# A change to a kernel

A Trainium2 kernel in raw Bass. Each change is traced through the code before it is run; then its result is given, and at the end why.

## The inputs

From the reference program:

~~~python
D_MODEL = 2048
BATCH = 1
SEQ = 256
DEPTH = 1
HEAD_DIM = 128
N_ATT_HEADS = 8
N_KV_GROUPS = 2
HEADS_PER_GROUP = N_ATT_HEADS // N_KV_GROUPS
ATT_WIDTH = N_ATT_HEADS * HEAD_DIM
KV_WIDTH = N_KV_GROUPS * HEAD_DIM
N_CONV_GROUPS = 8
CONV_WIDTH = N_CONV_GROUPS * HEAD_DIM
MIX_WIDTH = ATT_WIDTH + CONV_WIDTH
N_MIX_GROUPS = N_ATT_HEADS + N_CONV_GROUPS
N_BRANCH = 3
CMP_BLOCK = 32
CMP_STRIDE = 16
CMP_HIDDEN = 512
SLC_BLOCK = 64
N_SELECT = 16
WINDOW = 512
Q_BLOCK = 128
CONV_K = 3
PEER_HEADS = 8
N_KEYS = 128
N_EXPERTS = N_KEYS * N_KEYS
PEER_QDIM = 256
PEER_HALF = PEER_QDIM // 2
PEER_TOPK = 16
TOKEN_CHUNK = 128
ALPHA = (2.0 * DEPTH) ** 0.25
BETA = (8.0 * DEPTH) ** -0.25
LN_EPS = 1e-5
RMS_EPS = 1e-6
NEG_INF = -1e30
FORCE_BONUS = 1e4
SPLIT_SIZES = (ATT_WIDTH, KV_WIDTH, KV_WIDTH, KV_WIDTH, KV_WIDTH, KV_WIDTH, KV_WIDTH,
               N_ATT_HEADS * N_BRANCH, CONV_WIDTH, CONV_WIDTH, CONV_WIDTH)
IN_WIDTH = sum(SPLIT_SIZES)
def setup_inputs(seed: int = 0) -> dict:
    key = jax.random.key(seed)
    ks = jax.random.split(key, 24)
    L, D = DEPTH, D_MODEL
    nrm = lambda k, shape, sc: jax.random.normal(k, shape, jnp.float32) * sc
    col_scale = np.concatenate([
        np.ones(ATT_WIDTH), np.ones(KV_WIDTH), np.full(KV_WIDTH, BETA), np.ones(KV_WIDTH),
        np.full(KV_WIDTH, BETA), np.ones(KV_WIDTH), np.full(KV_WIDTH, BETA),
        np.ones(N_ATT_HEADS * N_BRANCH), np.full(CONV_WIDTH, BETA), np.ones(CONV_WIDTH),
        np.ones(CONV_WIDTH)]).astype(np.float32)
    return {
        'x': nrm(ks[0], (BATCH, SEQ, D), 1.0),
        'w_in': nrm(ks[1], (L, D, IN_WIDTH), D ** -0.5) * jnp.asarray(col_scale),
        'cmp_k_pos': nrm(ks[2], (L, CMP_BLOCK, HEAD_DIM), 0.1),
        'cmp_k_w1': nrm(ks[3], (L, CMP_BLOCK * HEAD_DIM, CMP_HIDDEN), (CMP_BLOCK * HEAD_DIM) ** -0.5),
        'cmp_k_b1': nrm(ks[4], (L, CMP_HIDDEN), 0.01),
        'cmp_k_w2': nrm(ks[5], (L, CMP_HIDDEN, HEAD_DIM), CMP_HIDDEN ** -0.5),
        'cmp_v_pos': nrm(ks[6], (L, CMP_BLOCK, HEAD_DIM), 0.1),
        'cmp_v_w1': nrm(ks[7], (L, CMP_BLOCK * HEAD_DIM, CMP_HIDDEN), (CMP_BLOCK * HEAD_DIM) ** -0.5),
        'cmp_v_b1': nrm(ks[8], (L, CMP_HIDDEN), 0.01),
        'cmp_v_w2': nrm(ks[9], (L, CMP_HIDDEN, HEAD_DIM), CMP_HIDDEN ** -0.5),
        'conv_w': nrm(ks[10], (L, CONV_K, CONV_WIDTH), 0.5),
        'head_norm_g': 1.0 + nrm(ks[11], (L, MIX_WIDTH), 0.02),
        'w_out': nrm(ks[12], (L, MIX_WIDTH, D), BETA * MIX_WIDTH ** -0.5),
        'ln1_g': 1.0 + nrm(ks[13], (L, D), 0.02),
        'ln1_b': nrm(ks[14], (L, D), 0.01),
        'w_query': nrm(ks[15], (L, D, PEER_HEADS * PEER_QDIM), D ** -0.5),
        'sub_keys': nrm(ks[16], (L, PEER_HEADS, 2, N_KEYS, PEER_HALF), PEER_HALF ** -0.5),
        'expert_u': nrm(ks[17], (L, N_EXPERTS, D), D ** -0.5),
        'expert_v': nrm(ks[18], (L, N_EXPERTS, D), BETA),
        'ln2_g': 1.0 + nrm(ks[19], (L, D), 0.02),
        'ln2_b': nrm(ks[20], (L, D), 0.01),
    }
def setup_inputs(seed=0):
    import zlib
    import numpy as np
    out = dict(_drawn_inputs(seed))
    spreads = {}
    factors = {'cmp_k_pos': 3.051, 'cmp_k_b1': 31.207, 'cmp_v_b1': 2.96, 'ln2_g': 8.508, 'ln2_b': 16.746}
    for name, (base, spread) in spreads.items():
        noise = np.random.default_rng([zlib.crc32(name.encode()), seed]).standard_normal(out[name].shape)
        drawn = base * np.exp(spread * noise) if base else spread * noise
        out[name] = __import__('jax').numpy.asarray(drawn.astype(out[name].dtype))
    for name, factor in factors.items():
        out[name] = (out[name] * factor).astype(out[name].dtype)
    return out
~~~

## The kernel

This version passes the check below. Parts that the changes do not touch are left out, as marked.

~~~python
import concourse.bass as bass
from concourse import mybir
F32 = mybir.dt.float32
F32R = mybir.dt.float32r
BF16 = mybir.dt.bfloat16
U32 = mybir.dt.uint32
ALU = mybir.AluOpType
ACT = mybir.ActivationFunctionType
AX = mybir.AxisListType
P = 128
D = 2048
SEQ = 256
KC = D // P
HD = 128
NH, NG = 8, 2
# ... lines 16 to 23 left out
NCMP = (SEQ - 32) // 16 + 1
CHID = 512
NKEY = 128
TOPK = 16
# ... lines 28 to 33 stand in the diff
LN_EPS = 1e-5
RMS_EPS = 1e-6
MASKED = 1e30
SLOPES = [2.0 ** (-8.0 * (h + 1) / NH) for h in range(NH)]
S_KV = 0
S_CMP = S_KV + 16
S_GRP = S_CMP + 64
GRP_SLOTS = 80
S_OUT = S_GRP + NG * GRP_SLOTS
S_Q = S_OUT + 64
def build(nc, x, w_in, cmp_k_pos, cmp_k_w1, cmp_k_b1, cmp_k_w2, cmp_v_pos, cmp_v_w1, cmp_v_b1, cmp_v_w2,
# ... lines 45 to 49 left out
    wout_v = w_out[0].rearrange("(k p) c -> p k c", p=P)
    wq_v = w_query[0].rearrange("(k p) c -> p k c", p=P)
# ... lines 52 to 54 left out
    def at(name, shape, dt, offset=None):
        n = 2 if dt is BF16 else 4
        for s in shape[1:]:
            n *= s
        if offset is None:
            offset, top[0] = top[0], top[0] + (n + 31) // 32 * 32
        assert offset + n <= nc.sbuf_usable_end, name
        return nc.alloc_sbuf_tensor_at(name, shape, dt, offset=offset)
    K = 1024
    o_act = top[0]
# ... lines 65 to 68 left out
    o_ring = top[0]
    w_ring = at("w_ring", [P, 4, 8, 256], F32, o_ring)
    oc = o_ring + 16 * K
    top[0] = oc + 128 * K
    xh = at("xh", [P, 2, D], F32, oc + 16 * K)
# ... lines 74 to 76 left out
    def tmp(name, shape, dt=F32):
        n = 4
        for s in shape[1:]:
            n *= s
        t = at(name, shape, dt, pos[0])
        pos[0] += (n + 31) // 32 * 32
        assert pos[0] <= oc + 112 * K, name
        return t
# ... lines 85 to 112 left out
    norm_g = tmp("norm_g", [P, 2, 4])
    kc_g = tmp("kc_g", [P, 16])
# ... lines 115 to 126 stand in the diff
    y_sb = tmp("y_sb", [P, 8, SEQ])
    sq = tmp("sq", [P, 8, SEQ])
# ... lines 129 to 134 left out
    hidT = at("hidT", [P, 2, 4, 32], F32, oc + 44 * K)
    w2 = at("w2", [P, 2, 4, HD], F32, oc + 46 * K)
# ... lines 137 to 147 stand in the diff
        n = 4
        for s in shape[1:]:
# ... lines 150 to 168 left out
    u_dot = at("u_dot", [P, NU, TOPK], F32, oc + 99 * K)
    u_act = at("u_act", [P, NU, TOPK], F32, oc + 100 * K)
    gate = at("gate", [P, NU, TOPK], F32, oc + 101 * K)
    n_max = at("n_max", [P, NU], F32, oc + 102 * K)
    g_sum = at("g_sum", [P, NU], F32, oc + 102 * K + 64)
    g_inv = at("g_inv", [P, NU], F32, oc + 102 * K + 128)
    l2st = at("l2st", [P, 2, 4, 6], F32, oc + 102 * K + 192)
# ... lines 176 to 189 stand in the diff
        tr_done tr_hi tr_lo params_T params_ok gw_hi_ok gw_ready gate_mm gate_sig gate_ok
        blk_raw blk_hi_ok blk_ready hid_mm hid_ready hidT_mm hidT_ok cmp_mm cmp_ok
# ... lines 192 to 198 stand in the diff
    s_w = [nc.alloc_semaphore(f"s_w{i}") for i in range(4)]
    s_x = [nc.alloc_semaphore(f"s_x{i}") for i in range(4)]
    s_w1 = [nc.alloc_semaphore(f"s_w1_{i}") for i in range(4)]
    s_u = [nc.alloc_semaphore(f"s_u{i}") for i in range(RU)]
    s_v = [nc.alloc_semaphore(f"s_v{i}") for i in range(RV)]
    def bview(i, *shape):
        n = 1
        for s in shape:
            n *= s
        names_ = "abc"[:len(shape)]
        if len(shape) == 1:
# ... lines 210 to 215 stand in the diff
    def _(sp):
        def load_w(c, src, after):
            if after is not None:
                sp.wait_ge(S["lo_done"], after)
            for n in range(2):
                sp.dma_start(w_ring[:, c % 4, 4 * n:4 * n + 4, :], src[:, 4 * n:4 * n + 4, :]
                             ).then_inc(s_w[c % 4], 16)
        def load_x(q):
            sp.dma_start(xh[:, :, 512 * q:512 * q + 512], x_v[:, :, 512 * q:512 * q + 512]).then_inc(s_x[q], 16)
        for c in range(4):
# ... lines 226 to 228 left out
            t, hh = divmod(c, 2)
            load_w(c, win_v[:, 8 * hh:8 * hh + 8, KV0 + 256 * t:KV0 + 256 * t + 256], None)
        with sp.Fori(0, NG) as g:
            for t in range(10):
                for hh in range(2):
                    c = 2 * t + hh
                    after = S_GRP + GRP_SLOTS * g + 4 * (c - 3) if c >= 4 else 4 + 4 * c + (S_GRP + GRP_SLOTS - 16) * g
                    if t < 2:
                        sp.wait_ge(S["lo_done"], after)
                        for b in range(2):
                            src = kv_v[t, bass.ds(g, 1), b].rearrange("g p k c -> p k (g c)")
                            sp.dma_start(w_ring[:, c % 4, :, 128 * b:128 * b + 128],
                                         src[:, 8 * hh:8 * hh + 8, :]).then_inc(s_w[c % 4], 16)
# ... lines 242 to 253 stand in the diff
                         ).then_inc(S["s_ln2row"], 16)
        for t in range(2):
            for q in range(4):
                sp.wait_ge(S["final_ok"], 4 * t + q + 1)
                sp.dma_start(out_v[:, t, 512 * q:512 * q + 512], xh[:, t, 512 * q:512 * q + 512]
                             ).then_inc(S["s_out"], 16)
        sp.wait_ge(S["s_out"], 16 * 8)
    @block.gpsimd
    def _(pool):
# ... lines 263 to 294 left out
        for i in range(16):
            if i < 4:
                pool.wait_ge(s_w[i], 32)
            else:
# ... lines 299 to 309 stand in the diff
                pool.wait_ge(S["ids_ok"], n + 1)
            if m >= RU:
                pool.wait_ge(S["dots_done"], m - RU + 1)
            nc.gpsimd.indirect_dma_start(out=u_slot[m % RU][:, :], out_offset=None, in_=expert_u[0],
                                         in_offset=bass.IndirectOffsetOnAxis(ap=eid[:, n, k:k + 1], axis=0)
# ... lines 315 to 331 stand in the diff
        def tile(kind, acc, s, lo=0, hi=8):
            for c in range(lo, hi):
                pe.wait_ge(S["lo_done"], s + c + 1)
                r = c % 4
                for kk in range(2):
                    k = 2 * c + kk
                    for b in range(2):
                        o = bank[acc][:, 256 * b:256 * b + 256]
                        half = slice(128 * b, 128 * b + 128)
                        if kind == "T":
                            w = slice(256 * kk + 128 * b, 256 * kk + 128 * b + 128)
                            pairs = ((w_hi[:, r, w], act_hi[:, k, :]), (w_hi[:, r, w], act_lo[:, k, :]),
                                     (w_lo[:, r, w], act_hi[:, k, :]))
                        else:
                            a_hi, a_lo = (act_hi, act_lo) if kind == "V" else (mix_hi, mix_lo)
                            w = slice(256 * kk, 256 * kk + 256)
                            pairs = ((a_hi[:, k, half], w_hi[:, r, w]), (a_hi[:, k, half], w_lo[:, r, w]),
                                     (a_lo[:, k, half], w_hi[:, r, w]))
                        for n, (st, mv) in enumerate(pairs):
                            ins = nc.tensor.matmul(o, st, mv, start=(k == 0 and b == 0 and n == 0),
                                                   stop=(k == KC - 1 and n == 2), skip_group_check=True)
                ins.then_inc(S["slot_used"], 1)
# ... lines 354 to 361 stand in the diff
                for t in range(2):
                    col = 128 * (2 * u + kk)
                    ins = nc.tensor.transpose(bank[4 + u % 4][:, 256 * kk + 128 * t:256 * kk + 128 * t + 128],
                                              xh[:, t, col:col + 128], ident[:, :])
            ins.then_inc(S["tr_done"], 1)
        def first_tile(n0, s, units):
            for c in range(8):
                for u in range(units[c - 1] if c else 0, units[c]):
                    transpose_unit(n0, u)
                pe.wait_ge(S["tr_lo"], n0 + c + 1)
                tile("T", 0, s, c, c + 1)
# ... lines 373 to 375 left out
        nc.tensor.transpose(bank[2][:, 0:104], prow[0:104, :], ident[0:104, 0:104]).then_inc(S["params_T"], 1)
        tile("T", 1, S_KV + 8)
        pe.wait_ge(S["gw_ready"], 1)
        for t in range(2):
            tk = slice(128 * t, 128 * t + 128)
            for k in range(KC):
# ... lines 382 to 384 left out
                ins = nc.tensor.matmul(o, act_lo[:, k, tk], gw_hi[:, k, :], start=False, stop=(k == KC - 1))
        ins.then_inc(S["gate_mm"], 1)
        pe.wait_ge(S["s_const"], 1)
        pe.wait_ge(S["params_ok"], 1)
        for kv in range(2):
            pe.wait_ge(S["blk_ready"], kv + 1)
            o = bank[(2, 4)[kv]][0:30, :]
            for j in range(32):
                q = 32 * kv + j
                pe.wait_ge(S["lo_done"], S_CMP + q + 1)
                nc.tensor.matmul(o, blk_hi[:, kv, j, :], w_hi[:, q % 4, :], start=(j == 0), stop=False)
                nc.tensor.matmul(o, blk_hi[:, kv, j, :], w_lo[:, q % 4, :], start=False, stop=False)
                nc.tensor.matmul(o, blk_lo[:, kv, j, :], w_hi[:, q % 4, :], start=False, stop=False
                                 ).then_inc(S["slot_used"], 1)
# ... lines 399 to 401 left out
        for kv in range(2):
            for m in range(4):
                o = bank[5][:, 128 * kv + 32 * m:128 * kv + 32 * m + 30]
                ins = nc.tensor.transpose(o, hid[0:30, kv, 128 * m:128 * m + 128], ident[0:30, 0:30])
        ins.then_inc(S["hidT_mm"], 1)
# ... lines 407 to 410 left out
        for g in range(NG):
            for m in range(4):
                ins = nc.tensor.matmul(bank[7][0:NCMP, 128 * g:128 * g + 128], hidT[:, 1, m, 15 * g:15 * g + 15],
                                       w2[:, 1, m, :], start=(m == 0), stop=(m == 3))
        ins.then_inc(S["cmp_mm"], 1)
        pe.wait_ge(S["cmp_ok"], 1)
        pe.wait_ge(S["gate_sig"], 1)
        with pe.Fori(0, NG) as g:
            s = S_GRP + GRP_SLOTS * g
            def score(r):
# ... lines 421 to 426 left out
                for t in range(2):
                    ins = nc.tensor.matmul(bank[3][:, 256 + 16 * t:272 + 16 * t], qT[:, r, 128 * t:128 * t + 128],
                                           kc_g[:, :], start=True, stop=True)
                ins.then_inc(S["qk_done"], 1)
            def transpose_probs(r):
# ... lines 432 to 438 left out
                for t in range(2):
                    ins = nc.tensor.transpose(bank[5][0:16, 256 + 128 * t:384 + 128 * t], scc[:, t, :], ident[:, :])
                ins.then_inc(S["pt_done"], 1)
            def attend(r):
# ... lines 443 to 450 left out
                for t, parts in ((0, parts0), (1, parts1)):
                    for n, (vv, pp) in enumerate(parts):
                        ins = nc.tensor.matmul(bank[6][:, 128 * t:128 * t + 128], vv, pp,
                                               start=(n == 0), stop=(n == len(parts) - 1))
                ins.then_inc(S["o_done"], 1)
            pe.wait_ge(S["acc_dve"], 4 * g + 1)
            tile("T", 0, s)
            pe.wait_ge(S["acc_dve"], 4 * g + 2)
            tile("V", 1, s + 8)
            pe.wait_ge(S["acc_act"], 6 * g + 1)
            tile("T", 0, s + 16)
            pe.wait_ge(S["acc_act"], 6 * g + 2)
            tile("T", 1, s + 24)
            pe.wait_ge(S["acc_act"], 6 * g + 3)
            pe.wait_ge(S["grp_ready"], g + 1)
            score(0)
            tile("T", 0, s + 32)
            transpose_probs(0)
            score(1)
            pe.wait_ge(S["acc_act"], 6 * g + 4)
            tile("T", 1, s + 40)
# ... lines 472 to 474 left out
            pe.wait_ge(S["acc_act"], 6 * g + 5)
            tile("T", 0, s + 48)
# ... lines 477 to 479 left out
            pe.wait_ge(S["acc_dve"], 4 * g + 3)
            tile("T", 1, s + 56)
            attend(2)
            transpose_probs(3)
            pe.wait_ge(S["acc_dve"], 4 * g + 4)
            tile("T", 0, s + 64)
            attend(3)
            pe.wait_ge(S["acc_act"], 6 * g + 6)
            tile("T", 1, s + 72, 0, 4)
            def mean_square(n):
                pe.wait_ge(S["squared"], 4 * g + n + 1)
                nc.tensor.matmul(bank[2 + n][:, :], ones[:, :],
                                 sq[:, 2 * n:2 * n + 2, :].rearrange("p a t -> p (a t)"),
                                 start=True, stop=True).then_inc(S["norm_mm"], 1)
            for n in range(3):
# ... lines 495 to 537 stand in the diff
                if k == 0:
# ... lines 539 to 544 stand in the diff
                                           v_slot[m % RV][:, 512 * q:512 * q + 512],
                                           start=m % (TOPK * PH) == 0, stop=m % (TOPK * PH) == TOPK * PH - 1)
                ins.then_inc(S["v_used"], 1)
    @block.scalar
    def _(act):
# ... lines 550 to 555 left out
            (b1row[0:1, 1, :], cmp_v_b1),
            (gw[:, :, :], win_v[:, :, GATE0:GATE0 + 24]),
# ... lines 558 to 563 stand in the diff
        def hi_w(s, c, n):
            for q in range(c, c + n):
                if q % 4 == 0:
                    act.wait_ge(s_w[(q // 4) % 4], s_count(s, q))
                if not (isinstance(s, int) and s + q < 4):
                    act.wait_ge(S["slot_used"], s + q - 3)
                src = w_ring[:, (q // 4) % 4, 2 * (q % 4):2 * (q % 4) + 2, :].rearrange("p k c -> p (k c)")
                nc.scalar.activation(w_hi[:, q % 4, :], src, ACT.Copy).then_inc(S["hi_done"], 1)
# ... lines 572 to 575 left out
        def transpose_hi(n0, u):
            act.wait_ge(S["tr_done"], n0 + u + 1)
            nc.scalar.activation(act_hi[:, 2 * u:2 * u + 2, :], bview(4 + u % 4, 2, SEQ), ACT.Copy
                                 ).then_inc(S["tr_hi"], 1)
# ... lines 580 to 585 left out
        nc.scalar.activation(gw_hi[:, :, :], gw[:, :, :], ACT.Copy).then_inc(S["gw_hi_ok"], 1)
        hi_w(S_KV, 8, 8)
        for kv in range(2):
            act.wait_ge(S["blk_raw"], kv + 1)
            nc.scalar.activation(blk_hi[:, kv, :, :], blk[:, :, :], ACT.Copy).then_inc(S["blk_hi_ok"], 1)
        def hi_cmp(q0, q1):
            for q in range(q0, q1):
                if q % 4 == 0:
                    act.wait_ge(s_w1[(q // 4) % 4], 16 * (q // 16 + 1))
                act.wait_ge(S["slot_used"], S_CMP + q - 3)
# ... lines 596 to 610 left out
        with act.Fori(0, NG) as g:
            s = S_GRP + GRP_SLOTS * g
            def expo(r, c):
# ... lines 614 to 622 left out
                for t in range(2):
                    ins = nc.scalar.activation(scc[:, t, 0:NCMP], scc[:, t, 0:NCMP], ACT.Exp,
                                               bias=nmx[:, 4 + t:5 + t], accum_out=sums[:, 4 + t:5 + t])
# ... lines 626 to 634 left out
            def tile_out(dst, src, end, scale=1.0):
                act.wait_ge(S["slot_used"], s + end)
                nc.scalar.activation(dst, src, ACT.Copy, scale=scale).then_inc(S["acc_act"], 1)
# ... lines 638 to 678 left out
            def mix_part(k, n0, n1):
                act.wait_ge(S["mixf_ready"], 2 * g + k + 1)
                if n0 == 0:
                    nc.scalar.activation(mix_hi[:, bass.ds(R * g, R), :], y_sb[:, 0:4, :], ACT.Copy)
                    n0 = 2
                w = 2 * (n1 - n0)
                nc.scalar.activation(mix_hi[:, bass.ds(R * g + NH + 2 * n0 - 4, w), :],
                                     y_sb[:, 2 * n0:2 * n1, :], ACT.Copy).then_inc(S["mix_hi_ok"], 1)
# ... lines 687 to 690 left out
            hi_w(s, 76, 3)
            inverse_rms(0, 3)
            hi_w(s, 80, 1)
            mix_part(0, 0, 3)
            hi_w(s, 81, 1)
            act.wait_ge(S["y_conv"], 2 * g + 2)
            square(3)
# ... lines 698 to 745 stand in the diff
                                 accum_out=g_sum[:, n:n + 1]).then_inc(S["exp_ok"], 1)
        def gelu_unit(n):
            act.wait_ge(S["dots_done"], TOPK * (n + 1))
            nc.scalar.activation(u_act[:, n, :], u_dot[:, n, :], ACT.Gelu_apprx_tanh).then_inc(S["gelu_ok"], 1)
# ... lines 750 to 772 stand in the diff
    def _(dve):
        V = nc.vector
        def lo_w(s, c, n):
            for q in range(c, c + n):
                dve.wait_ge(S["hi_done"], s + q + 1)
                src = w_ring[:, (q // 4) % 4, 2 * (q % 4):2 * (q % 4) + 2, :].rearrange("p k c -> p (k c)")
                V.tensor_tensor(w_lo[:, q % 4, :], src, w_hi[:, q % 4, :].bitcast(F32), ALU.subtract
                                ).then_inc(S["lo_done"], 1)
        def transpose_lo(n0, u):
            dve.wait_ge(S["tr_hi"], n0 + u + 1)
            V.tensor_tensor(act_lo[:, 2 * u:2 * u + 2, :], bview(4 + u % 4, 2, SEQ),
                            act_hi[:, 2 * u:2 * u + 2, :].bitcast(F32), ALU.subtract).then_inc(S["tr_lo"], 1)
# ... lines 785 to 790 left out
        V.tensor_copy(params[:, :], bank[2][:, 0:104]).then_inc(S["params_ok"], 1)
# ... lines 792 to 795 left out
        def blocks(kv):
            dve.wait_ge(S["slot_used"], S_KV + 8 * (kv + 1))
            for g in range(NG):
                for hh in range(2):
                    src = bank[kv][:, 256 * g + 16 * hh:256 * g + 16 * hh + 240].rearrange("p (n s) -> p s n", s=16)
                    add = params[:, 40 + 32 * kv + 16 * hh:56 + 32 * kv + 16 * hh].unsqueeze(2).to_broadcast([P, 16, NCMP])
                    V.tensor_tensor(blk[:, 16 * hh:16 * hh + 16, 15 * g:15 * g + 15], src, add, ALU.add)
            dve.drain().then_inc(S["blk_raw"], 1)
            dve.drain().then_inc(S["acc_dve"], 1)
# ... lines 805 to 809 left out
        def lo_cmp(q0, q1):
            for q in range(q0, q1):
                dve.wait_ge(S["hi_done"], S_CMP + q + 1)
                V.tensor_tensor(w_lo[:, q % 4, :], w1_ring[:, (q // 4) % 4, q % 4, :],
                                w_hi[:, q % 4, :].bitcast(F32), ALU.subtract).then_inc(S["lo_done"], 1)
# ... lines 815 to 834 left out
        with dve.Fori(0, NG) as g:
# ... lines 836 to 838 left out
            def bias(r):
# ... lines 840 to 854 left out
            def scale(r):
# ... lines 856 to 935 left out
            def normed(k, n0, n1):
                for n in range(n0, n1):
                    dve.wait_ge(S["rms_ok"], 4 * g + n + 1)
                    for b in range(2 * n, 2 * n + 2):
                        ins = V.scalar_tensor_tensor(y_sb[:, b, :], y_sb[:, b, :], norm_g[:, b // 4, b % 4:b % 4 + 1],
# ... lines 941 to 943 left out
                ins.then_inc(S["mixf_ready"], 1)
            def mix_part(k, n0, n1):
                dve.wait_ge(S["mix_hi_ok"], 2 * g + k + 1)
                if n0 == 0:
                    V.tensor_tensor(mix_lo[:, bass.ds(R * g, R), :], y_sb[:, 0:4, :],
                                    mix_hi[:, bass.ds(R * g, R), :].bitcast(F32), ALU.subtract)
                    n0 = 2
                w = 2 * (n1 - n0)
                blocks_ = bass.ds(R * g + NH + 2 * n0 - 4, w)
                V.tensor_tensor(mix_lo[:, blocks_, :], y_sb[:, 2 * n0:2 * n1, :],
                                mix_hi[:, blocks_, :].bitcast(F32), ALU.subtract).then_inc(S["mix_ready"], 1)
            normed(0, 0, 3)
            lo_w(s, 80, 1)
            conv_out(1, 1, 80)
            mix_part(0, 0, 3)
# ... lines 959 to 977 stand in the diff
                V.bn_aggr(mv[:, t, :], st[:, t, :, :])
            dve.drain().then_inc(done_var, 1)
# ... lines 980 to 982 left out
        def norm_cols(buf, mv, rs_, g_row, b_row, q, ready, tiles=(0, 1)):
            cols = slice(512 * q, 512 * q + 512)
            for t in tiles:
                V.scalar_tensor_tensor(buf[:, t, cols], buf[:, t, cols], mv[:, t, 0:1], g_row[:, cols],
                                       ALU.subtract, ALU.mult)
            dve.drain()
            for t in tiles:
                ins = V.scalar_tensor_tensor(buf[:, t, cols], buf[:, t, cols], rs_[:, t:t + 1], b_row[:, cols],
# ... lines 991 to 1011 stand in the diff
            dve.drain()
            for a in range(2):
# ... lines 1014 to 1054 left out
        def dot(n, k):
            m = TOPK * n + k
            dve.wait_ge(s_u[m % RU], 16 * (m // RU + 1))
            V.scalar_tensor_tensor(u_slot[m % RU][:, :], u_slot[m % RU][:, :], 1.0, xh[:, n // PH, :], ALU.mult, ALU.mult,
                                   accum_out=u_dot[:, n, k:k + 1]).then_inc(S["dots_done"], 1)
        def gates_of(n):
            dve.wait_ge(S["exp_ok"], n + 1)
            V.reciprocal(g_inv[:, n:n + 1], g_sum[:, n:n + 1])
            dve.wait_ge(S["gelu_ok"], n + 1)
            dve.drain()
# ... lines 1065 to 1074 stand in the diff
                V.bn_stats(l2st[:, t, q, :], xh[:, t, 512 * q:512 * q + 512])
            dve.drain()
            V.bn_aggr(l2mv[:, t, :], l2st[:, t, :, :])
            dve.drain().then_inc(S["var2_ok"], 1)
        def finish(t):
            dve.wait_ge(S["std2_ok"], t + 1)
            V.reciprocal(l2rs[:, t:t + 1], l2rs[:, t:t + 1])
# ... lines 1082 to 1102 stand in the diff
_INS = ['x', 'w_in', 'cmp_k_pos', 'cmp_k_w1', 'cmp_k_b1', 'cmp_k_w2', 'cmp_v_pos', 'cmp_v_w1', 'cmp_v_b1',
        'cmp_v_w2', 'conv_w', 'head_norm_g', 'w_out', 'ln1_g', 'ln1_b', 'w_query', 'sub_keys', 'expert_u',
# ... lines 1105 to 1120 left out
~~~

## The check

Each version is built for the chip and then run in the instruction-level simulator with its race detector on. The run must end, and the outputs must be finite and agree with the reference within bounds. A version can fail by a data race, a semaphore race, a deadlock, NaN or inf, wrong values, a read of memory that it has not written, or a refusal by the build. The simulator fills memory that was never written with NaN and refuses most reads of bytes that still belong to an earlier tile.

## Change 1, to the kernel above

~~~diff
--- before.py
+++ after.py
@@ -28,6 +28,8 @@
 NU = 16
 RU = 8
 RV = 8
+LAG = 2
+DVE_PICKS = tuple((n, k) for n in (NU - 2, NU - 1) for k in (2, 5, 8, 11, 14))
 PH = 8
 ALPHA = 2.0 ** 0.25
 SCALE = HD ** -0.5
@@ -115,12 +117,8 @@
     vc_g = tmp("vc_g", [16, HD])
     ones = tmp("ones", [P, P])
     onerow = tmp("onerow", [1, 32])
-    eps = tmp("eps", [P, 2])
     b1row = tmp("b1row", [1, 2, CHID])
     gsig = tmp("gsig", [P, 2, 3 * NH])
-    lnst = tmp("lnst", [P, 2, 8, 6])
-    lnmv = tmp("lnmv", [P, 2, 2])
-    lnrs = tmp("lnrs", [P, 2])
     assert pos[0] <= oc + 96 * K, pos[0] - oc
     c_sb = tmp("c_sb", [P, 2, SEQ])
     cv = tmp("cv", [P, 2, SEQ])
@@ -137,11 +135,10 @@
     gw = at("gw", [P, KC, 24], F32, oc + 50 * K)
     gw_hi = at("gw_hi", [P, KC, 24], F32R, oc + 52 * K)
     gw_lo = at("gw_lo", [P, KC, 24], F32R, oc + 54 * K)
-    ln_g = at("ln_g", [P, D], F32, oc + 112 * K)
-    ln_b = at("ln_b", [P, D], F32, oc + 120 * K)
-    skeys = at("skeys", [P, 16, P], F32, oc + 32 * K)
-    skT = at("skT", [P, 16, P], F32, oc + 40 * K)
-    qp = at("qp", [P, 2, 2, SEQ], F32, oc + 48 * K)
+    hT = at("hT", [P, KC, SEQ], F32, o_act)
+    skeys = at("skeys", [P, 16, P], F32, o_act + 16 * K)
+    ln_g = at("ln_g", [P, D], F32, o_act + 24 * K)
+    ln_b = at("ln_b", [P, D], F32, oc + 64 * K)
     scores = at("scores", [P, 16, 2, NKEY], F32, oc + 112 * K)
     rpos = [oc + 104 * K]
     def rtmp(name, shape, dt=F32):
@@ -176,14 +173,24 @@
     l2mv = at("l2mv", [P, 2, 2], F32, oc + 102 * K + 384)
     l2rs = at("l2rs", [P, 2], F32, oc + 102 * K + 416)
     eps2 = at("eps2", [P, 1], F32, oc + 102 * K + 448)
-    u_slot = [at(f"u_slot{i}", [P, D], F32, (oc + 64 * K if i < 4 else o_act - 32 * K) + 8 * K * i) for i in range(RU)]
-    v_slot = [at(f"v_slot{i}", [P, D], F32, o_act + 32 * K + 8 * K * i if i < 6 else oc + 32 * K + 8 * K * (i - 6))
-              for i in range(RV)]
+    u_home = [o_act + 16 * K + 8 * K * i for i in range(4)] + [oc + 64 * K + 8 * K * i for i in range(4)]
+    v_home = [oc + 32 * K, oc + 40 * K] + [o_ring + 8 * K * i for i in range(4)] + [o_act, o_act + 8 * K]
+    u_slot = [at(f"u_slot{i}", [P, D], F32, u_home[i]) for i in range(RU)]
+    v_slot = [at(f"v_slot{i}", [P, D], F32, v_home[i]) for i in range(RV)]
     diag = at("diag", [P, 2, TOPK, P], F32, oc + 48 * K)
     ln2g_sb = at("ln2g_sb", [P, D], F32, oc + 112 * K)
     ln2b_sb = at("ln2b_sb", [P, D], F32, oc + 120 * K)
     ident = at("ident", [P, P], F32)
     iota16 = at("iota16", [P, 16], F32)
+    skT = at("skT", [P, 16, P], F32)
+    qp = at("qp", [P, 2, 2, SEQ], F32)
+    eps = at("eps", [P, 2], F32)
+    lnst = at("lnst", [P, 2, 8, 6], F32)
+    lnmv = at("lnmv", [P, 2, 2], F32)
+    lnrs = at("lnrs", [P, 2], F32)
+    lnnb = at("lnnb", [P, 2], F32)
+    lnrow = at("lnrow", [32, P], F32)
+    lncol = at("lncol", [P, 32], F32)
     psum_all = nc.alloc_psum_tensor("psum_all", [P, 8, 512], F32)
     bank = [psum_all[:, i, :] for i in range(8)]
     names = """s_ident s_const s_small s_cw2 s_skeys s_lnrow s_ln2row s_out
@@ -192,7 +199,8 @@
         hi_done lo_done slot_used acc_act acc_dve grp_ready
         qk_done biased exps probs_ready pt_done pt_act pt_dve o_done y_att
         squared y_conv norm_mm rms_ok mixf_ready mix_hi_ok mix_ready
-        var_ok std_ok ln1_done sk_mm sk_ok score_mm score_ok
+        var_ok std_ok shift_ok xn_dve xn_act xt_mm hT_act hT_dve h1_ok lncol_mm lncol_ok s_lncol
+        sk_mm sk_ok wq_used q0_mm qp_ok score_mm score_ok v_dve
         ids_ok exp_ok dots_done gelu_ok coef_ok diag_ok v_used acc_taken eps2_ok var2_ok std2_ok
         final_ok""".split()
     S = {n: nc.alloc_semaphore(n) for n in names}
@@ -210,6 +218,8 @@
             return bank[i][:, 0:n]
         return bank[i][:, 0:n].rearrange("p (%s) -> p %s" % (" ".join(names_), " ".join(names_)),
                                          **dict(zip(names_, shape)))
+    def pe_count(m):
+        return m + 1 - sum(1 for n, k in DVE_PICKS if TOPK * n + k <= m)
     block_cm = nc.Block()
     block = block_cm.__enter__()
     @block.sync
@@ -242,12 +252,15 @@
                         continue
                     col = (0, 256, C0, U0, B0, C0 + 256, U0 + 256, B0 + 256)[t - 2] + 512 * g
                     load_w(c, win_v[:, 8 * hh:8 * hh + 8, bass.ds(col, 256)], after)
-        for s0, view in ((S_OUT, wout_v), (S_Q, wq_v)):
-            with sp.Fori(0, 4) as j:
-                for c in range(4):
-                    t, hh = divmod(c, 2)
-                    load_w(c, view[:, 8 * hh:8 * hh + 8, bass.ds(512 * j + 256 * t, 256)],
-                           s0 + 16 * j + 4 * (c - 3))
+        with sp.Fori(0, 4) as j:
+            for c in range(4):
+                t, hh = divmod(c, 2)
+                load_w(c, wout_v[:, 8 * hh:8 * hh + 8, bass.ds(512 * j + 256 * t, 256)], S_OUT + 16 * j + 4 * (c - 3))
+        for c in range(2 * PH):
+            h, hh = divmod(c, 2)
+            if c >= 4:
+                sp.wait_ge(S["wq_used"], c - 3)
+            load_w(c, wq_v[:, 8 * hh:8 * hh + 8, 256 * h:256 * h + 256], S_Q + 4 * (c - 3) if c < 4 else None)
         sp.wait_ge(S["ids_ok"], NU)
         for row, src in ((ln2g_sb, ln2_g), (ln2b_sb, ln2_b)):
             sp.dma_start(row[:, :], src.partition_broadcast(P).rearrange("p a d -> p (a d)")
@@ -299,11 +312,16 @@
                 pool.wait_ge(S["lo_done"], S_CMP + 4 * (i - 3))
             pool.dma_start(w1_ring[:, i % 4, :, :], w1_v[i // 8][:, 4 * (i % 8):4 * (i % 8) + 4, :]
                            ).then_inc(s_w1[i % 4], 16)
-        pool.wait_ge(S["lo_done"], S_CMP + 64)
+        pool.wait_ge(S["slot_used"], S_OUT + 8)
+        pool.dma_start(skeys[:, :, :], sub_keys[0].rearrange("h c n d -> n (h c) d")).then_inc(S["s_skeys"], 16)
         pool.dma_start(ln_g[:, :], ln1_g.partition_broadcast(P).rearrange("p a d -> p (a d)")).then_inc(S["s_lnrow"], 16)
         pool.dma_start(ln_b[:, :], ln1_b.partition_broadcast(P).rearrange("p a d -> p (a d)")).then_inc(S["s_lnrow"], 16)
-        pool.wait_ge(S["slot_used"], S_Q)
-        pool.dma_start(skeys[:, :, :], sub_keys[0].rearrange("h c n d -> n (h c) d")).then_inc(S["s_skeys"], 16)
+        pool.wait_ge(S["s_lnrow"], 32)
+        pool.wait_ge(S["xt_mm"], 8)
+        nc.gpsimd.tensor_tensor(xh[:, 1, :], xh[:, 1, :], ln_g[:, :], ALU.mult)
+        pool.drain()
+        nc.gpsimd.tensor_tensor(xh[:, 1, :], xh[:, 1, :], ln_b[:, :], ALU.add)
+        pool.drain().then_inc(S["h1_ok"], 1)
         def gather_u(n, k):
             m = TOPK * n + k
             if k == 0:
@@ -315,17 +333,24 @@
                                          ).then_inc(s_u[m % RU], 16)
         def gather_v(n, k):
             m = TOPK * n + k
+            if m == 2:
+                pool.wait_ge(S["wq_used"], 2 * PH)
             if m >= RV:
-                pool.wait_ge(S["v_used"], m - RV + 1)
+                old = divmod(m - RV, TOPK)
+                if old in DVE_PICKS:
+                    pool.wait_ge(S["v_dve"], DVE_PICKS.index(old) + 1)
+                else:
+                    pool.wait_ge(S["v_used"], pe_count(m - RV))
             nc.gpsimd.indirect_dma_start(out=v_slot[m % RV][:, :], out_offset=None, in_=expert_v[0],
                                          in_offset=bass.IndirectOffsetOnAxis(ap=eid[:, n, k:k + 1], axis=0)
                                          ).then_inc(s_v[m % RV], 16)
-        for k in range(TOPK):
-            gather_u(0, k)
+        for n in range(LAG):
+            for k in range(TOPK):
+                gather_u(n, k)
         for n in range(NU):
             for k in range(TOPK):
-                if n + 1 < NU:
-                    gather_u(n + 1, k)
+                if n + LAG < NU:
+                    gather_u(n + LAG, k)
                 gather_v(n, k)
     @block.tensor
     def _(pe):
@@ -354,8 +379,6 @@
         def transpose_unit(n0, u):
             if u % 2 == 0 and n0 == 0:
                 pe.wait_ge(s_x[u // 2], 16)
-            if u % 2 == 0 and n0:
-                pe.wait_ge(S["ln1_done"], u // 2 + 1)
             if n0 + u >= 4:
                 pe.wait_ge(S["tr_lo"], n0 + u - 3)
             for kk in range(2):
@@ -495,43 +518,80 @@
                 mean_square(n)
             tile("T", 1, s + 72, 4, 8)
             mean_square(3)
-        pe.wait_ge(S["mix_ready"], 2 * NG - 1)
-        with pe.Fori(0, 4) as j:
+        def out_tiles(j):
             for t in range(2):
                 pe.wait_ge(S["acc_dve"], 1 + 4 * NG + 2 * j + t)
                 tile("M", t, S_OUT + 16 * j + 8 * t, 0, 7)
                 pe.wait_ge(S["mix_ready"], 2 * NG)
                 tile("M", t, S_OUT + 16 * j + 8 * t, 7, 8)
-        pe.wait_ge(S["acc_dve"], 2 + 4 * NG + 8)
-        first_tile(8, S_Q, (3, 4, 5, 6, 7, 8, 8, 8))
+        pe.wait_ge(S["mix_ready"], 2 * NG - 1)
+        with pe.Fori(0, 3) as j:
+            out_tiles(j)
+        pe.wait_ge(S["s_lncol"], 32)
+        nc.tensor.transpose(bank[2][:, 0:32], lnrow[0:32, :], ident[0:32, 0:32]).then_inc(S["lncol_mm"], 1)
         pe.wait_ge(S["s_skeys"], 16)
-        pe.wait_ge(S["tr_lo"], 16)
         for n in range(4):
             for i in range(4):
                 ins = nc.tensor.transpose(bank[4 + n][:, 128 * i:128 * i + 128], skeys[:, 4 * n + i, :], ident[:, :])
             ins.then_inc(S["sk_mm"], 1)
-        def scores_of(h, b):
-            pe.wait_ge(S["acc_act"], 6 * NG + h + 1)
-            for t in range(2):
+        out_tiles(3)
+        def transpose_h(u):
+            if u % 2 == 0:
+                pe.wait_ge(S["xn_dve"], u // 2 + 1)
+                pe.wait_ge(S["xn_act"], u // 2 + 1)
+            if u < 4:
+                pe.wait_ge(S["sk_ok"], u + 1)
+            else:
+                pe.wait_ge(S[("hT_act", "hT_dve")[u % 2]], u // 2 - 1)
+            for kk in range(2):
+                for t in range(2):
+                    col = 128 * (2 * u + kk)
+                    ins = nc.tensor.transpose(bank[4 + u % 4][:, 256 * kk + 128 * t:256 * kk + 128 * t + 128],
+                                              xh[:, t, col:col + 128], ident[:, :])
+            ins.then_inc(S["xt_mm"], 1)
+        def query_half(h, c, b, t0, t1, k0, k1, last):
+            for k in range(k0, k1):
+                q = 2 * h + k // 8
+                if k % 8 == 0:
+                    pe.wait_ge(s_w[q % 4], 480 + 32 * (q // 4 + 1))
+                if h == 0 and t0 == 0 and k % 2 == 0:
+                    pe.wait_ge(S[("hT_act", "hT_dve")[k // 2 % 2]], k // 4 + 1)
+                ins = nc.tensor.matmul(bank[b][:, 256 * c + 128 * t0:256 * c + 128 * t1],
+                                       w_ring[:, q % 4, k % 8, 128 * c:128 * c + 128],
+                                       hT[:, k, 128 * t0:128 * t1], start=(k == 0), stop=(k == KC - 1))
+                if last and k % 8 == 7:
+                    ins.then_inc(S["wq_used"], 1)
+                elif c == 1 and k == KC - 1:
+                    ins.then_inc(S["q0_mm"], 1)
+        def scores_of(h, b, t0, t1, ready):
+            pe.wait_ge(S["qp_ok"], ready)
+            for t in range(t0, t1):
                 for c in range(2):
                     ins = nc.tensor.matmul(bank[2 + b][:, 256 * t + 128 * c:256 * t + 128 * c + 128],
-                                           qp[:, b, c, 128 * t:128 * t + 128],
-                                           skT[:, bass.ds(2 * h + c, 1), :].rearrange("p a n -> p (a n)"),
+                                           qp[:, b, c, 128 * t:128 * t + 128], skT[:, 2 * h + c, :],
                                            start=True, stop=True)
             ins.then_inc(S["score_mm"], 1)
-        def odd_tile(j):
-            tile("T", 1, S_Q + 16 * j + 8, 0, 4)
-            pe.wait_ge(S["sk_ok"], 4)
-            scores_of(2 * j, 0)
-            tile("T", 1, S_Q + 16 * j + 8, 4, 8)
-        odd_tile(0)
-        with pe.Fori(1, 4) as j:
-            pe.wait_ge(S["acc_act"], 6 * NG + 2 * j - 1)
-            tile("T", 0, S_Q + 16 * j, 0, 2)
-            scores_of(2 * j - 1, 1)
-            tile("T", 0, S_Q + 16 * j, 2, 8)
-            odd_tile(j)
-        scores_of(7, 1)
+        pe.wait_ge(S["acc_dve"], 2 + 4 * NG + 8)
+        for u in range(8):
+            transpose_h(u)
+            if u >= 3:
+                query_half(0, 0, 0, 0, 1, 2 * (u - 3), 2 * (u - 2), False)
+        query_half(0, 0, 0, 0, 1, 10, KC, False)
+        query_half(0, 1, 0, 0, 1, 0, KC, False)
+        query_half(0, 0, 1, 1, 2, 0, KC, False)
+        scores_of(0, 0, 0, 1, 1)
+        query_half(0, 1, 1, 1, 2, 0, KC, True)
+        for h in range(1, PH):
+            b = (h - 1) % 2
+            if h > 1:
+                pe.wait_ge(S["qp_ok"], h)
+            query_half(h, 0, b, 0, 2, 0, KC, False)
+            if h == 1:
+                scores_of(0, 1, 1, 2, 2)
+            else:
+                scores_of(h - 1, 1 - b, 0, 2, h + 1)
+            query_half(h, 1, b, 0, 2, 0, KC, True)
+        scores_of(PH - 1, (PH - 2) % 2, 0, 2, PH + 1)
         for n in range(NU):
             for k in range(TOPK):
                 m = TOPK * n + k
@@ -539,6 +599,8 @@
                     pe.wait_ge(S["diag_ok"], n + 1)
                 if m == TOPK * PH:
                     pe.wait_ge(S["acc_taken"], 1)
+                if (n, k) in DVE_PICKS:
+                    continue
                 pe.wait_ge(s_v[m % RV], 16 * (m // RV + 1))
                 for q in range(4):
                     ins = nc.tensor.matmul(bank[4 + q][:, :], diag[:, n % 2, k, :],
@@ -558,6 +620,8 @@
         ]
         for dst, src in small:
             act.dma_start(dst, src).then_inc(S["s_small"], 16)
+        act.dma_start(lnrow[0:16, :], ln1_g[0].rearrange("(b c) -> b c", c=P)).then_inc(S["s_lncol"], 16)
+        act.dma_start(lnrow[16:32, :], ln1_b[0].rearrange("(b c) -> b c", c=P)).then_inc(S["s_lncol"], 16)
         for kv in range(2):
             act.dma_start(w2[:, kv, :, :], (cmp_k_w2, cmp_v_w2)[kv][0].rearrange("(m p) d -> p m d", p=P)
                            ).then_inc(S["s_cw2"], 16)
@@ -698,48 +762,33 @@
             hi_w(s, 82, 2)
             inverse_rms(3, 4)
             mix_part(1, 3, 4)
-        with act.Fori(0, 4) as j:
+        with act.Fori(0, 3) as j:
             hi_w(S_OUT + 16 * j, 4, 16)
+        act.wait_ge(S["lncol_mm"], 1)
+        nc.scalar.activation(lncol[:, :], bank[2][:, 0:32], ACT.Copy).then_inc(S["lncol_ok"], 1)
+        for n in range(4):
+            act.wait_ge(S["sk_mm"], n + 1)
+            nc.scalar.activation(skT[:, 4 * n:4 * n + 4, :].rearrange("p a n -> p (a n)"), bank[4 + n][:, :],
+                                 ACT.Copy).then_inc(S["sk_ok"], 1)
+            if n == 1:
+                hi_w(S_OUT + 48, 4, 2)
+        hi_w(S_OUT + 48, 6, 10)
         nc.scalar.activation(lnrs[:, :], eps[:, :], ACT.Sqrt)
         act.drain()
         act.wait_ge(S["var_ok"], 1)
         nc.scalar.activation(lnrs[:, :], lnmv[:, :, 1], ACT.Sqrt, bias=eps[:, 1:2]).then_inc(S["std_ok"], 1)
-        for u in range(8):
-            transpose_hi(8, u)
-            if u >= 4:
-                hi_w(S_Q, u, 1)
-        def head_out(h, b, slots):
-            act.wait_ge(S["slot_used"], slots)
-            nc.scalar.activation(qp[:, b, :, :], bview(b, 2, SEQ), ACT.Copy).then_inc(S["acc_act"], 1)
-        def score_out(h, b):
-            act.wait_ge(S["score_mm"], h + 1)
-            nc.scalar.activation(scores[:, bass.ds(2 * h, 2), :, :], bview(2 + b, 2, 2, NKEY), ACT.Copy
-                                 ).then_inc(S["score_ok"], 1)
-        def sub_keys_out():
-            for n in range(4):
-                act.wait_ge(S["sk_mm"], n + 1)
-                nc.scalar.activation(skT[:, 4 * n:4 * n + 4, :].rearrange("p a n -> p (a n)"), bank[4 + n][:, :],
-                                     ACT.Copy).then_inc(S["sk_ok"], 1)
-        def q_rest(j, last):
-            s = S_Q + 16 * j
-            hi_w(s, 8, 4)
-            head_out(2 * j, 0, s + 8)
-            if isinstance(j, int) and j == 0:
-                sub_keys_out()
-            hi_w(s, 12, 3)
-            score_out(2 * j, 0)
-            hi_w(s, 15, 1 if last else 5)
-            head_out(2 * j + 1, 1, s + 16)
-        q_rest(0, False)
-        def q_body(j, last):
-            hi_w(S_Q + 16 * j, 4, 2)
-            score_out(2 * j - 1, 1)
-            hi_w(S_Q + 16 * j, 6, 2)
-            q_rest(j, last)
-        with act.Fori(1, 3) as j:
-            q_body(j, False)
-        q_body(3, True)
-        score_out(7, 1)
+        act.wait_ge(S["shift_ok"], 1)
+        for q in range(4):
+            cols = slice(512 * q, 512 * q + 512)
+            nc.scalar.activation(xh[:, 1, cols], xh[:, 1, cols], ACT.Identity, bias=lnnb[:, 1:2], scale=lnrs[:, 1:2]
+                                 ).then_inc(S["xn_act"], 1)
+        for u in range(0, 8, 2):
+            act.wait_ge(S["xt_mm"], u + 1)
+            for kk in range(2):
+                k = 2 * u + kk
+                ins = nc.scalar.activation(hT[:, k, :], bank[4 + u % 4][:, SEQ * kk:SEQ * kk + SEQ], ACT.Identity,
+                                           bias=lncol[:, 16 + k:17 + k], scale=lncol[:, k:k + 1])
+            ins.then_inc(S["hT_act"], 1)
         def expo_gate(n):
             act.wait_ge(S["ids_ok"], n + 1)
             nc.scalar.activation(g_exp[:, n, :], b_val[:, n, :], ACT.Exp, bias=n_max[:, n:n + 1],
@@ -750,23 +799,46 @@
         def diagonals(n):
             act.wait_ge(S["coef_ok"], n + 1)
             if n >= 2:
-                act.wait_ge(S["v_used"], TOPK * (n - 1))
+                act.wait_ge(S["v_used"], pe_count(TOPK * (n - 1) - 1))
             for k in range(TOPK):
+                if (n, k) in DVE_PICKS:
+                    continue
                 ins = nc.scalar.activation(diag[:, n % 2, k, :], ident[:, :], ACT.Copy, scale=gate[:, n, k:k + 1])
             ins.then_inc(S["diag_ok"], 1)
         def root(t):
             act.wait_ge(S["var2_ok"], t + 1)
             nc.scalar.activation(l2rs[:, t:t + 1], l2mv[:, t, 1:2], ACT.Sqrt, bias=eps2[:, 0:1]
                                  ).then_inc(S["std2_ok"], 1)
-        act.wait_ge(S["score_ok"], 8)
-        expo_gate(0)
+        def query_out(h, b, t0, t1):
+            if h == 0 and t0 == 0:
+                act.wait_ge(S["q0_mm"], 1)
+            else:
+                act.wait_ge(S["wq_used"], 2 * h + 2)
+            nc.scalar.activation(qp[:, b, :, 128 * t0:128 * t1], bview(b, 2, SEQ)[:, :, 128 * t0:128 * t1], ACT.Copy
+                                 ).then_inc(S["qp_ok"], 1)
+        def score_out(h, b, t0, t1, done):
+            act.wait_ge(S["score_mm"], done)
+            nc.scalar.activation(scores[:, 2 * h + t0:2 * h + t1, :, :],
+                                 bview(2 + b, 2, 2, NKEY)[:, t0:t1, :, :], ACT.Copy).then_inc(S["score_ok"], 1)
+        query_out(0, 0, 0, 1)
+        score_out(0, 0, 0, 1, 1)
+        query_out(0, 1, 1, 2)
+        score_out(0, 1, 1, 2, 2)
+        for h in range(1, PH):
+            b = (h - 1) % 2
+            query_out(h, b, 0, 2)
+            if h == 3:
+                expo_gate(0)
+            if h == 5:
+                expo_gate(1)
+            score_out(h, b, 0, 2, h + 2)
         act.wait_ge(S["eps2_ok"], 1)
         for n in range(NU):
-            if n + 1 < NU:
+            if 1 < n + 1 < NU:
                 expo_gate(n + 1)
             gelu_unit(n)
             diagonals(n)
-            if n == PH + 1:
+            if n == PH + LAG:
                 root(0)
         root(1)
     @block.vector
@@ -959,19 +1031,23 @@
             lo_w(s, 81, 3)
             normed(1, 3, 4)
             mix_part(1, 3, 4)
-        with dve.Fori(0, 4) as j:
-            s = S_OUT + 16 * j
+        def out_rows(j, t):
+            dve.wait_ge(S["slot_used"], S_OUT + 16 * j + 8 * t + 8)
+            cols = xh[:, :, bass.ds(512 * j + 256 * t, 256)]
+            V.scalar_tensor_tensor(cols, cols, ALPHA, bview(t, 2, 256), ALU.mult, ALU.add).then_inc(S["acc_dve"], 1)
+            dve.drain()
+            for tt in range(2):
+                V.bn_stats(lnst[:, tt, bass.ds(2 * j + t, 1), :].rearrange("p a s -> p (a s)"),
+                           xh[:, tt, bass.ds(512 * j + 256 * t, 256)])
+        with dve.Fori(0, 3) as j:
             for t in range(2):
-                lo_w(s, 8 * t + 4, 7)
-                dve.wait_ge(S["slot_used"], s + 8 * t + 8)
-                cols = xh[:, :, bass.ds(512 * j + 256 * t, 256)]
-                V.scalar_tensor_tensor(cols, cols, ALPHA, bview(t, 2, 256), ALU.mult, ALU.add
-                                       ).then_inc(S["acc_dve"], 1)
-                dve.drain()
-                for tt in range(2):
-                    V.bn_stats(lnst[:, tt, bass.ds(2 * j + t, 1), :].rearrange("p a s -> p (a s)"),
-                               xh[:, tt, bass.ds(512 * j + 256 * t, 256)])
-                lo_w(s, 8 * t + 11, 1)
+                lo_w(S_OUT + 16 * j, 8 * t + 4, 7)
+                out_rows(j, t)
+                lo_w(S_OUT + 16 * j, 8 * t + 11, 1)
+        lo_w(S_OUT + 48, 4, 7)
+        out_rows(3, 0)
+        lo_w(S_OUT + 48, 11, 5)
+        out_rows(3, 1)
         def mean_rstd(st, mv, rs_, done_var, done_std):
             dve.drain()
             for t in range(2):
@@ -991,21 +1067,28 @@
                                              ALU.mult, ALU.add)
             ins.then_inc(ready, 1)
         mean_rstd(lnst, lnmv, lnrs, S["var_ok"], S["std_ok"])
+        V.scalar_tensor_tensor(lnnb[:, :], lnmv[:, :, 0], -1.0, lnrs[:, :], ALU.mult, ALU.mult).then_inc(S["shift_ok"], 1)
+        for q in range(4):
+            cols = slice(512 * q, 512 * q + 512)
+            V.tensor_scalar(xh[:, 0, cols], xh[:, 0, cols], lnmv[:, 0, 0:1], lnrs[:, 0:1], ALU.subtract, ALU.mult
+                            ).then_inc(S["xn_dve"], 1)
+        dve.wait_ge(S["lncol_ok"], 1)
+        for u in range(1, 8, 2):
+            dve.wait_ge(S["xt_mm"], u + 1)
+            for kk in range(2):
+                k = 2 * u + kk
+                ins = V.tensor_scalar(hT[:, k, :], bank[4 + u % 4][:, SEQ * kk:SEQ * kk + SEQ], lncol[:, k:k + 1],
+                                      lncol[:, 16 + k:17 + k], ALU.mult, ALU.add)
+            ins.then_inc(S["hT_dve"], 1)
         dve.wait_ge(S["s_lnrow"], 32)
-        norm_cols(xh, lnmv, lnrs, ln_g, ln_b, 0, S["ln1_done"])
-        norm_cols(xh, lnmv, lnrs, ln_g, ln_b, 1, S["ln1_done"])
-        for u in range(8):
-            transpose_lo(8, u)
-            if u >= 4:
-                lo_w(S_Q, u, 1)
-            if u in (1, 3):
-                norm_cols(xh, lnmv, lnrs, ln_g, ln_b, 2 + u // 2, S["ln1_done"])
-        lo_w(S_Q, 8, 12)
-        with dve.Fori(1, 3) as j:
-            lo_w(S_Q + 16 * j, 4, 16)
-        lo_w(S_Q + 48, 4, 12)
+        V.tensor_tensor(xh[:, 0, :], xh[:, 0, :], ln_g[:, :], ALU.mult)
+        dve.drain()
+        V.tensor_tensor(xh[:, 0, :], xh[:, 0, :], ln_b[:, :], ALU.add)
+        dve.drain()
         def ids(n):
             t, h = divmod(n, PH)
+            if n < PH:
+                dve.wait_ge(S["score_ok"], (1, 3, 4, 5, 6, 7, 8, 9)[h])
             src = scores[:, 2 * h + t, :, :]
             for a in range(2):
                 V.max(t_val[:, a, 0:8], src[:, a, :])
@@ -1065,10 +1148,10 @@
             V.scalar_tensor_tensor(gate[:, n, :], u_act[:, n, :], g_inv[:, n:n + 1], g_exp[:, n, :],
                                    ALU.mult, ALU.mult).then_inc(S["coef_ok"], 1)
         def take(t):
-            dve.wait_ge(S["v_used"], TOPK * PH * (t + 1))
+            dve.wait_ge(S["v_used"], pe_count(TOPK * PH * (t + 1) - 1))
             for q in range(4):
                 cols = xh[:, t, 512 * q:512 * q + 512]
-                ins = V.scalar_tensor_tensor(cols, cols, ALPHA, bank[4 + q][:, :], ALU.mult, ALU.add)
+                ins = V.scalar_tensor_tensor(cols, cols, 1.0 if t else ALPHA, bank[4 + q][:, :], ALU.mult, ALU.add)
             ins.then_inc(S["acc_taken"], 1)
             dve.drain()
             for q in range(4):
@@ -1082,21 +1165,33 @@
             dve.drain()
             for q in range(4):
                 norm_cols(xh, l2mv, l2rs, ln2g_sb, ln2b_sb, q, S["final_ok"], (t,))
-        dve.wait_ge(S["score_ok"], 8)
+        def add_pick(n, k):
+            m = TOPK * n + k
+            dve.wait_ge(s_v[m % RV], 16 * (m // RV + 1))
+            V.scalar_tensor_tensor(xh[:, 1, :], v_slot[m % RV][:, :], gate[:, n, k:k + 1], xh[:, 1, :], ALU.mult, ALU.add)
+            dve.drain().then_inc(S["v_dve"], 1)
+        V.memset(eps2[:, :], LN_EPS).then_inc(S["eps2_ok"], 1)
         ids(0)
-        V.memset(eps2[:, :], LN_EPS).then_inc(S["eps2_ok"], 1)
         for n in range(NU):
+            if n == PH:
+                dve.wait_ge(S["h1_ok"], 1)
             for k in range(TOPK):
                 dot(n, k)
-                if k == 0 and n:
+                if k == 2 and n:
                     gates_of(n - 1)
                 if k == 1 and n + 1 < NU:
                     ids(n + 1)
-                if k == 2 and n == PH + 1:
+                if k == 4 and n == PH + LAG:
                     take(0)
         gates_of(NU - 1)
+        V.tensor_scalar(xh[:, 1, :], xh[:, 1, :], ALPHA, None, ALU.mult)
+        dve.drain()
+        for n, k in DVE_PICKS[:len(DVE_PICKS) // 2]:
+            add_pick(n, k)
         dve.wait_ge(S["s_ln2row"], 32)
         finish(0)
+        for n, k in DVE_PICKS[len(DVE_PICKS) // 2:]:
+            add_pick(n, k)
         take(1)
         finish(1)
     block_cm.__exit__(None, None, None)
~~~

### Trace

1. Hunks in order.
- Adds `LAG = 2` and `DVE_PICKS`, units 14 and 15, k = 2, 5, 8, 11, 14.
- Drops `eps`, `lnst`, `lnmv`, `lnrs` from `tmp`.
- Adds `hT` at `o_act`; moves `skeys`, `ln_g`, `ln_b` to `o_act`+16K, `o_act`+24K, `oc`+64K.
- New homes for `u_slot`, `v_slot`; `skT`, `qp` and the layer-norm scratch go on `top`.
- New semaphores; `ln1_done` removed; `pe_count` added.
- Sync: `w_query` loads wait on `lo_done` for c < 4, then on `wq_used`.
- Pool: `skeys` and ln rows load after `slot_used >= S_OUT + 8`; gain and bias on `xh[:, 1]`; gathers run LAG units ahead.
- PE: `out_tiles`, transposes into banks 2 and 4 to 7, `transpose_h`, fp32 `query_half`, `scores_of`; picks skipped.
- ACT: `lnrow` loads, `lncol` and `skT` copies, normalisation of `xh[:, 1]`, even `hT` units, `query_out`, `score_out`.
- DVE: `out_rows`, `lnnb`, normalisation of `xh[:, 0]`, odd `hT` units, `ids` waits, `add_pick`, `take` scale, new order in the unit loop.

2. Constants. S_CMP = 16, S_GRP = 80, S_OUT = 240, S_Q = 304. `s_w` per ring slot: 32 from the opening loads, 2 × 5 × 32 = 320 from the groups, 128 from `w_out`, total 480. This agrees with `480 + 32 * (q // 4 + 1)`: 512 for q = 0, 608 for q = 15.

3. `lo_done` total. The DVE loop covers slots 244 to 291; `lo_w(S_OUT + 48, 4, 7)` and `lo_w(S_OUT + 48, 11, 5)` cover 292 to 303, ending at 304. ACT's `hi_w` covers 244 to 291, 292 to 293, 294 to 303. The query loads for c = 0 to 3 wait for 292, 296, 300, 304, all reachable. For c = 4, `wq_used >= 1` follows the `last` pass at k = 7, the final reader of slot 0; `wq_used` ends at 16, which `2 * PH` and `2 * h + 2` at h = 7 meet.

4. Banks 2 and 4 to 7 before `out_tiles(3)`. The `lnrow` transpose follows `mix_ready >= 2 * NG`, which follows `rms_ok`, so bank 2 has been read. `transpose_h` waits `sk_ok >= u + 1` for u < 4; u = 4 waits `hT_act >= 1` (unit 0, bank 4), u = 7 waits `hT_dve >= 2` (unit 3, bank 7). `query_half` at k = 14 waits `hT_dve >= 4`, unit 7, columns 14 and 15. These match the producers.

5. Query banks. Bank 0 takes h = 0, tokens 0 to 127, groups c = 0 then c = 1, one after the other; the Trainium skill, page PSUM — Partial Sum Buffer, states that a starting matmul clears written-bits and leaves data, so finished c = 0 survives. `q0_mm` fires once. h = 1 rewrites bank 0 after `scores_of(0, 0, 0, 1, 1)` waited `qp_ok >= 1`. h = 2 writes bank 1 after `qp_ok >= 2`; h = 7 writes bank 0 after `qp_ok >= 7`, the copy of h = 5. ACT overwrites `qp[:, b]` after its own `score_out` waited on the matmul that read it.

6. Score banks. Can a score matmul overwrite bank 2 or 3 during ACT's copy? `scores_of(1, 0, ...)` writes bank 2 after `qp_ok >= 3`. That copy is `query_out(1)`, which stands two ACT instructions behind `score_out(0, 0, 0, 1, 1)`, the reader of bank 2. The PSUM page gives ScalarE a strict FIFO queue; the order rests on that completion coming from a later instruction of the same queue. The `ids` table (1, 3, ..., 9) matches nine `score_ok` increments.

7. DVE neighbours of the new lines. `lnnb` reads `lnrs` straight after `mean_rstd`; that function's tail, where a reciprocal and any drain would stand, is left out. The gain multiply on `xh[:, 0, :]` must follow PE's transposes: the last odd unit waits `xt_mm >= 8`, which closes it. The four normalising writes reach it through `xn_dve`, PE and `xt_mm`. Pool waits `xt_mm >= 8` too, and drains between its two operations. `dot` on tile 1 waits `h1_ok`.

8. Aliased homes. `v_slot` 2 to 5 lie on `w_ring`, slots 6 and 7 on `hT`; `if m == 2: pool.wait_ge(S["wq_used"], 2 * PH)` precedes all of them. `u_slot[1]` covers `ln_g` and `u_slot[4]` covers `ln_b`. DVE's reads of those rows are drained before `ids(0)`, Pool's by `pool.drain()`, and the gathers wait `ids_ok >= 1`. `skeys` and `ln_g` land after `slot_used >= 248`, later than the last "T" tile at slot 239. The layout from `o_act` and what lay at `oc`+64K are left out, so overlap with `mix_lo` or `y_sb` cannot be formed; `mix_ready >= 4` precedes 248 in any case for `y_sb`.

9. Gather ring against DVE order, early. Pool issues 32 `gather_u` first. `gather_u(1, 0)` waits `ids_ok >= 2`; DVE issues `ids(1)` after `dot(0, 1)`, needing only m = 0, 1. `gather_u(2, 0)` (m = 32) waits `ids_ok >= 3` and `dots_done >= 25`; `ids(2)` comes after `dot(1, 1)`, and m ≤ 24 is already gathered. ACT's `expo_gate(0)` sits after `query_out(3)`; `gates_of(0)` at `dot(1, 2)` needs `gelu_unit(0)`, after all scores, none of which wait on DVE dots. `wq_used` needs only PE, ACT and Sync. No cycle here.

10. Gather ring at the tile switch. PE at m = 128 waits `acc_taken`, from `take(0)` after `dot(10, 4)`, m = 164. Pool issues `gather_u(10, 4)` in round n = 8 after `gather_v(8, 3)`, m = 131, which waits `v_used >= 124`, inside tile 0. `take(0)` waits `v_used >= 128`, needing `gather_v(7, 15)`, issued after `gather_u(9, 15)`, and `diag_ok >= 8`. Both precede. In steady state `gather_v(n, 8)` needs `diag_ok >= n + 1`, from `gates_of(n)` at `dot(n + 1, 2)`, gathered a round earlier. ACT's `root(0)` after `diagonals(10)` needs `gates_of(10)` at `dot(11, 2)`, which follows `take(0)`.

11. Picks. `gather_v(14, 10)` (m = 234) reuses pick (14, 2) and waits `v_dve >= 1`, given only after `gates_of(15)`. All `gather_u` were issued in round 13, so the dots finish. ACT's `diagonals(14)` waits `pe_count(207)` = 208, reachable; then `expo_gate`, `gelu_unit(15)` follow. `add_pick(14, 11)` needs m = 235, whose old slot m = 227 is PE's, `pe_count(227)` = 227. `finish(0)` needs `root(0)`, already done. `add_pick(15, 14)`, m = 254, needs `pe_count(246)` = 240, after `diagonals(15)` at `pe_count(223)` = 224. The last PE matmul, m = 255, is no pick, carries `stop`, and `pe_count(255)` = 246 ends the count.

12. Values. Tile 1 is scaled by ALPHA once after its last dot, picks are added, `take(1)` uses 1.0. `gate[:, 15]` reaches `add_pick` after a drain. `lncol` columns 0 to 15 hold gains, 16 to 31 biases, as indexed.

13. Space. `skT` 8 KiB, `qp` 4 KiB and about 1.3 KiB of scratch are added above `top`; the size from `o_act` is left out, so the total cannot be formed.

14. Weighing. No printed count, wait or alias fails. The riskiest access is PE's rewrite of score banks 2 and 3, closed by `pe.wait_ge(S["qp_ok"], ready)` on a later ACT copy; next come the unseen drain before `lnnb` and the unformed space sum. The forecast is a pass, with a data race as the likeliest alternative.

Verdict before the run: it passes the check (chance of passing: 62 in 100).

### Result

The version passed the check. It also gave the right result on a Trainium2 chip.

## Why change 1 passed

A near version failed with a data race:

~~~text
PsumBankConflict: PSUM bank conflict (core 0): Activation READ(psum_all) and the earlier DVE READ(psum_all) both use PSUM bank 4, partitions 0-31, and nothing orders them: the earlier instruction is DVE instruction #552 and engine Activation is only synchronized with DVE instructions through #548.
[cut]
~~~

From that version to this one:

~~~diff
--- before.py
+++ after.py
@@ -543,6 +543,5 @@
                 pe.wait_ge(S["sk_ok"], u + 1)
             else:
-                pe.wait_ge(S["hT_act"], u - 3)
-                pe.wait_ge(S["hT_dve"], u - 3)
+                pe.wait_ge(S[("hT_act", "hT_dve")[u % 2]], u // 2 - 1)
             for kk in range(2):
                 for t in range(2):
@@ -557,6 +556,5 @@
                     pe.wait_ge(s_w[q % 4], 480 + 32 * (q // 4 + 1))
                 if h == 0 and t0 == 0 and k % 2 == 0:
-                    pe.wait_ge(S["hT_act"], k // 2 + 1)
-                    pe.wait_ge(S["hT_dve"], k // 2 + 1)
+                    pe.wait_ge(S[("hT_act", "hT_dve")[k // 2 % 2]], k // 4 + 1)
                 ins = nc.tensor.matmul(bank[b][:, 256 * c + 128 * t0:256 * c + 128 * t1],
                                        w_ring[:, q % 4, k % 8, 128 * c:128 * c + 128],
@@ -785,9 +783,11 @@
             nc.scalar.activation(xh[:, 1, cols], xh[:, 1, cols], ACT.Identity, bias=lnnb[:, 1:2], scale=lnrs[:, 1:2]
                                  ).then_inc(S["xn_act"], 1)
-        for u in range(8):
+        for u in range(0, 8, 2):
             act.wait_ge(S["xt_mm"], u + 1)
-            nc.scalar.activation(hT[:, 2 * u, :], bank[4 + u % 4][:, 0:SEQ], ACT.Identity,
-                                 bias=lncol[:, 16 + 2 * u:17 + 2 * u], scale=lncol[:, 2 * u:2 * u + 1]
-                                 ).then_inc(S["hT_act"], 1)
+            for kk in range(2):
+                k = 2 * u + kk
+                ins = nc.scalar.activation(hT[:, k, :], bank[4 + u % 4][:, SEQ * kk:SEQ * kk + SEQ], ACT.Identity,
+                                           bias=lncol[:, 16 + k:17 + k], scale=lncol[:, k:k + 1])
+            ins.then_inc(S["hT_act"], 1)
         def expo_gate(n):
             act.wait_ge(S["ids_ok"], n + 1)
@@ -1074,8 +1074,11 @@
                             ).then_inc(S["xn_dve"], 1)
         dve.wait_ge(S["lncol_ok"], 1)
-        for u in range(8):
+        for u in range(1, 8, 2):
             dve.wait_ge(S["xt_mm"], u + 1)
-            V.tensor_scalar(hT[:, 2 * u + 1, :], bank[4 + u % 4][:, SEQ:2 * SEQ], lncol[:, 2 * u + 1:2 * u + 2],
-                            lncol[:, 17 + 2 * u:18 + 2 * u], ALU.mult, ALU.add).then_inc(S["hT_dve"], 1)
+            for kk in range(2):
+                k = 2 * u + kk
+                ins = V.tensor_scalar(hT[:, k, :], bank[4 + u % 4][:, SEQ * kk:SEQ * kk + SEQ], lncol[:, k:k + 1],
+                                      lncol[:, 16 + k:17 + k], ALU.mult, ALU.add)
+            ins.then_inc(S["hT_dve"], 1)
         dve.wait_ge(S["s_lnrow"], 32)
         V.tensor_tensor(xh[:, 0, :], xh[:, 0, :], ln_g[:, :], ALU.mult)
~~~

The deciding rule is in the Trainium skill, page PSUM — Partial Sum Buffer, and the message agrees. Two engines may not access one bank × quadrant unordered, even when both only read, and even at disjoint columns.

The exposed place is the evacuation of `transpose_h` from banks 4 to 7 into `hT`. The near version had ACT read `bank[4 + u % 4][:, 0:SEQ]` and DVE read `[:, SEQ:2 * SEQ]` of the same unit. Each waited on `xt_mm >= u + 1`, which orders it after PE but not after the other reader. The message names an Activation READ and DVE READ #552 in bank 4, and these copies are the only PSUM reads that the diff changes; bank 4 serves units 0 and 4, and the message does not say which.

The passing version splits by unit. `for u in range(0, 8, 2)` gives ACT banks 4 and 6, and `for u in range(1, 8, 2)` gives DVE banks 5 and 7. PE's waits are recounted to match: `u // 2 - 1` before a bank is reused, and `k // 4 + 1` before `hT` is read. ACT's earlier `skT` copies out of banks 5 and 7 reach DVE's reads through `sk_ok`, PE and `xt_mm`.

No chip run of the near version is shown; the page measures such overlaps as a collision error with wrong reads.

The trace in hindsight. Step 4 came closest: its PE waits are right, but it never asked whether ACT and DVE read one bank, and step 14 ranked banks 2 and 3 as riskiest.

False points:
- Step 6, "stands two ACT instructions behind": `query_out(1)` is the third after that `score_out`.
- Step 9, "none of which wait on DVE dots" and "`wq_used` needs only PE, ACT and Sync": `expo_gate(1)` waits `ids_ok >= 2`, which DVE gives after `dot(0, 1)`, and it stands on ACT before `score_out` of h = 5 and `query_out` of h = 6, whose `qp_ok >= 8` PE awaits before its last two `wq_used` increments. No cycle forms, since `ids(1)` needs only `score_ok >= 3` and the first two gathers.
- Step 11, "then `expo_gate`, `gelu_unit(15)` follow": no `expo_gate` follows `diagonals(14)`; `expo_gate(15)` precedes `gelu_unit(14)`.
- Step 13, "about 1.3 KiB": the scratch is 1152 bytes.

Steps 7, 8 and 13 rested on left-out lines. The result settles them: the build fit, and the detector flagged neither the `lnrs` read nor the aliases.

To carry over. When a change shares the evacuation of PSUM between ScalarE and VectorE, list the bank each engine reads on each trip. Check that no bank × quadrant is read by both without an order between them; disjoint columns and a common wait on PE do not supply one.
